# A change to a kernel

A Trainium2 kernel in raw Bass for eight cores. Each change is traced through the code before it is run; then its result is given, and at the end why.

## The inputs

From the reference program:

~~~python
D_MODEL = 1024
BATCH = 8
SEQ = 4096
DEPTH = 1
DEC_BATCH = 128
DEC_SEQ = 8
PAST_LEN = 16384
PAGE_SIZE = 128
MIX_WIDTH = D_MODEL
HG_WIDTH = MIX_WIDTH // 2
HG_EXPAND = 128
HG_HEADS = HG_WIDTH // HG_EXPAND
HG_DK = HG_EXPAND
HG_DV = HG_WIDTH // HG_HEADS
HG_CHUNK = 32
SWA_WIDTH = MIX_WIDTH - HG_WIDTH
SWA_HEAD_DIM = 64
SWA_Q_HEADS = SWA_WIDTH // SWA_HEAD_DIM
SWA_KV_HEADS = 2
SWA_GROUP = SWA_Q_HEADS // SWA_KV_HEADS
WINDOW = 128
SWA_SCALE = SWA_HEAD_DIM ** -0.5
D_FF = 4 * D_MODEL
EPS = 1e-6
IN_SPLITS = (HG_WIDTH, HG_WIDTH, HG_WIDTH, HG_WIDTH,
             SWA_Q_HEADS * SWA_HEAD_DIM, SWA_KV_HEADS * SWA_HEAD_DIM, SWA_KV_HEADS * SWA_HEAD_DIM)
N_IN = sum(IN_SPLITS)
kernel_name = 'hymba_hgrn2_swa_sink_decoder_step'
def setup_inputs(seed: int = 0) -> dict:
    key = jax.random.key(seed)
    ks = jax.random.split(key, 16)
    WB = min(WINDOW, PAST_LEN)
    nrm = jax.random.normal
    f32 = jnp.float32
    return {
        'x_prompt': nrm(ks[0], (BATCH, SEQ, D_MODEL), f32),
        'x_sample': nrm(ks[1], (DEC_BATCH, DEC_SEQ, D_MODEL), f32),
        'state_hgrn': 0.5 * nrm(ks[2], (DEPTH, DEC_BATCH, HG_HEADS, HG_DK, HG_DV), f32),
        'cache_swa_k': nrm(ks[3], (DEPTH, DEC_BATCH, WB, SWA_KV_HEADS, SWA_HEAD_DIM), f32),
        'cache_swa_v': nrm(ks[4], (DEPTH, DEC_BATCH, WB, SWA_KV_HEADS, SWA_HEAD_DIM), f32),
        'ln_mix': 1.0 + 0.02 * nrm(ks[5], (DEPTH, D_MODEL), f32),
        'w_in': nrm(ks[6], (DEPTH, D_MODEL, N_IN), f32) * D_MODEL ** -0.5,
        'lb_logits': 0.1 * nrm(ks[7], (DEPTH + 1, HG_HEADS * HG_DK), f32),
        'hg_norm': 1.0 + 0.02 * nrm(ks[8], (DEPTH, HG_DV), f32),
        'sinks': nrm(ks[9], (DEPTH, SWA_Q_HEADS), f32),
        'w_out': nrm(ks[10], (DEPTH, MIX_WIDTH, D_MODEL), f32) * MIX_WIDTH ** -0.5,
        'ln_mlp': 1.0 + 0.02 * nrm(ks[11], (DEPTH, D_MODEL), f32),
        'w_up': nrm(ks[12], (DEPTH, D_MODEL, D_FF), f32) * D_MODEL ** -0.5,
        'w_down': nrm(ks[13], (DEPTH, D_FF, D_MODEL), f32) * D_FF ** -0.5,
        'ln_final': 1.0 + 0.02 * nrm(ks[14], (D_MODEL,), f32),
    }
~~~

## The kernel

This version passes the check below. Parts that the changes do not touch are left out, as marked.

~~~python
import os
import numpy as np
import concourse.bass as bass
import concourse.mybir as mybir
from concourse.bass_utils import run_bass_kernel_spmd
F32 = mybir.dt.float32
BF16 = mybir.dt.bfloat16
AF = mybir.ActivationFunctionType
ALU = mybir.AluOpType
NCORES = 8
D = 1024
NT = 32
G = 4
NG = NT // G
NSLOT = 5
NCH = 24
EPS = 1e-6
W_DENSE = 0.25
W_ATT = 1.6
W_OUT = 0.6
W_WAIT = 3.0
W_SEQ = 1.2
PACE = 1.04
LEAD = 5
RIDE = 3
class Buf:
    __slots__ = ("ap", "w", "r", "al")
    def __init__(self, ap):
        self.ap = ap
        self.w = None
        self.r = {}
        self.al = ()
    def __getitem__(self, k):
        return self.ap[k]
# ... lines 35 to 40 left out
class Prog:
# ... lines 42 to 44 left out
        self.dcnt = {}
        self.E = {}
# ... lines 47 to 55 left out
    def _wait(self, e, tok):
        if tok is None:
            return
        sn, v = tok
        if e is self.E["pe"] and sn == "e_pe":
            return
        if e.waited.get(sn, 0) >= v:
            return
        e.h.wait_ge(self.sems[sn], v)
        e.waited[sn] = v
    def _deps(self, e, reads, writes):
        for b in reads:
            self._wait(e, b.w)
        for b in writes:
            self._wait(e, b.w)
            for sn, v in b.r.items():
                self._wait(e, (sn, v))
            for o in b.al:
                self._wait(e, o.w)
                for sn, v in o.r.items():
                    self._wait(e, (sn, v))
# ... lines 77 to 85 left out
    def op(self, en, fns, reads=(), writes=()):
        e = self.E[en]
        if callable(fns):
            fns = [fns]
        self._deps(e, reads, writes)
        ins = None
        for f in fns:
            ins = f(e.h)
        ins.then_inc(self.sems[e.semname], 1)
        e.n += 1
        tok = (e.semname, e.n)
        self._mark(tok, reads, writes)
        return tok
    def dma(self, out, in_, reads=(), writes=(), sem=None, q="sp"):
        e = self.E[q]
        sem = sem + "_" + q
        self.dsem(sem)
        self._deps(e, reads, writes)
        ins = e.h.dma_start(out=out, in_=in_)
        ins.then_inc(self.sems[sem], 16)
        self.dcnt[sem] += 16
        tok = (sem, self.dcnt[sem])
        self._mark(tok, reads, writes)
        return tok
    def wait_engines(self, waiters, targets):
        for wn in waiters:
            e = self.E[wn]
            for tn in targets:
                t = self.E[tn]
                if t.n > 0:
                    self._wait(e, (t.semname, t.n))
# ... lines 117 to 122 left out
    def take(self, free_shape, dt, parts=None):
# ... lines 124 to 145 left out
class NS:
    pass
def build_program(worder=None, weights=None):
    record = worder is None
    wsum = {}
    WORDER = [] if record else list(worder)
    nc = bass.Bass("TRN2", target_bir_lowering=False, dynamic_dma_scratch_size=1024)
    P = Prog(nc)
    def din(name, shape, dt=F32):
        return nc.dram_tensor(name, list(shape), dt, kind="ExternalInput").ap()
    def dout(name, shape, dt=F32):
        return nc.dram_tensor(name, list(shape), dt, kind="ExternalOutput").ap()
# ... lines 158 to 178 left out
    wbf_d = nc.dram_tensor("wbf", [NCH, 128, 4096], BF16).ap()
    final_toks = []
    def wait_final():
# ... lines 182 to 184 left out
        for sn_, v_ in mx.items():
            P._wait(P.E["sp"], (sn_, v_))
    def sb(name, free_shape, dt):
        return Buf(nc.alloc_sbuf_tensor("s_" + name, [128] + list(free_shape), dt)[:])
    C = NS()
    C.ident = sb("ident", [128], BF16)
    C.onesm = sb("onesm", [128], BF16)
# ... lines 192 to 198 stand in the diff
    C.seqmask = sb("seqmask", [16], F32)
    C.gfin = sb("gfin", [D], F32)
    C.lnmix = sb("lnmix", [8], F32)
    C.lnmlp = sb("lnmlp", [8], F32)
    C.wos = sb("wos", [8], F32)
    C.lbl = sb("lbl", [8], F32)
    C.hgn = sb("hgn", [1], F32)
    C.sinkT = sb("sinkT", [4], F32)
    C.esinkT = sb("esinkT", [4], F32)
    C.esinkB = sb("esinkB", [8], F32)
    C.dl = sb("dl", [4], F32)
    C.lb = sb("lb", [4], F32)
    C.oml = sb("oml", [4], F32)
    C.noml = sb("noml", [4], F32)
    C.homl = sb("homl", [4], F32)
    C.nhoml = sb("nhoml", [4], F32)
    C.bfm = sb("bfm", [4], F32)
    NXS = 8
    XR = nc.alloc_sbuf_tensor("XR", [128, NXS * 2048], BF16)
    xres = [Buf(XR[:, i * 2048:(i + 1) * 2048].bitcast(F32)) for i in range(NXS)]
# ... lines 219 to 224 stand in the diff
    class Cols:
        __slots__ = ("ap", "t")
        def __init__(self, ap, cut):
            self.ap = ap
            n = int(ap.shape[2])
            if cut == "cols":
                self.t = [Buf(ap[:, :, j * 128:(j + 1) * 128]) for j in range(n // 128)]
# ... lines 232 to 235 left out
    xnT = Cols(sb("xnT", [8, 512], BF16).ap, "cols")
    hnTs = [Cols(sb("hnT%d" % i, [8, 512], BF16).ap, "cols") for i in range(2)]
# ... lines 238 to 245 left out
    omT = Cols(sb("omT", [8, 512], BF16).ap, "cols")
    aT = Cols(sb("aT", [8, 512], BF16).ap, "rows")
    wring = [sb("wr%d" % i, [8, 512], BF16) for i in range(NSLOT)]
# ... lines 249 to 253 left out
    UBYTES = 37 * 1024
    U = nc.alloc_sbuf_tensor("U", [128, UBYTES // 2], BF16)
    banks = [Buf(nc.alloc_psum_tensor("pb%d" % i, [128, 512], F32)[:]) for i in range(8)]
    pfreeq = list(range(8))
    def psum():
        assert pfreeq, "out of PSUM banks"
        return banks[pfreeq.pop(0)]
    def pfree(b):
        for i, bb in enumerate(banks):
            if bb is b:
                assert i not in pfreeq
                pfreeq.append(i)
                return
        raise AssertionError("not a bank")
    def pool1(fn, writes, reads=()):
        return P.op("pool", fn, reads=reads, writes=writes)
    cl = [(C.lnmix, lnmix_d), (C.lnmlp, lnmlp_d), (C.lbl, lbl_d), (C.hgn, hgn_d), (C.sinkT, sinkT_d), (C.esinkB, sinkB_d)]
    for b, d_ in cl:
        P.dma(b.ap, d_, writes=[b], sem="cst")
    ctok = ("cst_sp", P.dcnt["cst_sp"])
    for b, _ in cl:
        b.w = ctok
    pool1(lambda e: e.memset(C.ident[:, :], 0.0), [C.ident])
    pool1(lambda e: e.affine_select(out=C.ident[:, :], in_=C.ident[:, :], pattern=[[-1, 128]], base=0,
                                    channel_multiplier=1, compare_op=ALU.not_equal, fill=1.0), [C.ident])
    pool1(lambda e: e.memset(C.onesm[:, :], 1.0 / 128.0), [C.onesm])
# ... lines 280 to 288 stand in the diff
    pool1(lambda e: e.affine_select(out=C.swm_cur[:, :], in_=C.swm_cur[:, :], pattern=[[0, 4], [1, 128]], base=0,
                                    channel_multiplier=-1, compare_op=ALU.is_ge, fill=0.0), [C.swm_cur])
    pool1(lambda e: e.memset(C.swm_prev[:, :], 1.0), [C.swm_prev])
    pool1(lambda e: e.affine_select(out=C.swm_prev[:, :], in_=C.swm_prev[:, :], pattern=[[0, 4], [-1, 128]], base=-1,
                                    channel_multiplier=1, compare_op=ALU.is_ge, fill=0.0), [C.swm_prev])
    pool1(lambda e: e.memset(C.seqmask[:, :], 1.0), [C.seqmask])
    pool1(lambda e: e.affine_select(out=C.seqmask[:, :], in_=C.seqmask[:, :], pattern=[[-8, 16]], base=0,
                                    channel_multiplier=1, compare_op=ALU.is_ge, fill=0.0), [C.seqmask])
    pool1(lambda e: e.affine_select(out=C.seqmask[:, :], in_=C.seqmask[:, :], pattern=[[8, 16]], base=7,
                                    channel_multiplier=-1, compare_op=ALU.is_ge, fill=0.0), [C.seqmask])
# ... lines 299 to 313 left out
    P.op("dve", lambda e: e.tensor_scalar(out=C.nhoml[:, :], in0=C.oml[:, :], scalar1=-0.5, scalar2=None, op0=ALU.mult),
         reads=[C.oml], writes=[C.nhoml])
    P.op("dve", lambda e: e.tensor_tensor(out=C.bfm[:, :], in0=C.lb[:, :], in1=C.homl[:, :], op=ALU.add),
         reads=[C.lb, C.homl], writes=[C.bfm])
    pool1(lambda e: e.memset(vS_all[:, :, :], 1.0), vS_t)
    pool1(lambda e: e.memset(Sall[:, :], 0.0), [SB])
    pool1(lambda e: e.memset(S_bf[:, :], 0.0), [S_bf])
    wslot_free = list(range(NSLOT))
# ... lines 322 to 332 stand in the diff
        P.dma(st.ap.rearrange("p a b -> p (a b)"), wall_d[cid][:, qi * 1024:(qi + 1) * 1024], writes=[st],
              sem="pl%d" % (qc["i"] % 4))
        qc["i"] += 1
# ... lines 336 to 360 stand in the diff
            q_cast()
# ... lines 362 to 370 stand in the diff
    def w_load(l):
        cid = WORDER[l]
        while any(q[0] == cid for q in qload + qcast):
            q_step()
        if any(wslot_free[0] == t_[1] or t_[0] == cid for t_ in stores):
            flush_stores()
# ... lines 377 to 383 stand in the diff
            qload.extend((cid, s_, qi) for qi in range(4))
            while qload and len(qcast) < 4:
                q_issue()
    def w_prefetch():
        if record:
            return
        while wslot_free and wr["next"] < len(WORDER):
            if qload and WORDER[wr["next"]] not in converted:
# ... lines 392 to 394 left out
    tk = {"i": 0, "every": 1}
    def tick():
        tk["i"] += 1
        if tk["i"] % tk["every"]:
            return
        q_step()
        for t_ in stores:
            t_[2] -= 1
# ... lines 403 to 408 stand in the diff
        if record:
            WORDER.append(cid)
        else:
            assert WORDER[u] == cid, (u, cid, WORDER[u])
        if u not in loaded:
            assert wr["next"] == u
            w_load(u)
            wr["next"] += 1
# ... lines 417 to 423 left out
    def carve():
        one = Carver(U[:, :], UBYTES)
        two = Carver(U[:, :], UBYTES)
        K = NS()
        K.sg4 = [one.take([512], F32) for _ in range(4)]
        K.gt = one.take([512], F32)
        K.kf = one.take([512], F32)
        K.bt = one.take([512], F32)
        K.Enb = one.take([512], F32)
        K.PT = [two.take([512], BF16) for _ in range(4)]
        K.ATm = two.take([512], BF16)
        K.kt_tok = two.take([512], BF16)
        K.St = two.take([512], F32)
        K.sqn = two.take([512], BF16)
        K.lnv = two.take([512], F32)
        K.rstdn = K.lnv
        K.t1 = two.take([512], BF16)
        K.dsum = two.take([512], F32)
        K.rden = K.dsum
        K.oS = two.take([512], BF16)
        K.den = two.take([8], F32)
        K.rd8 = two.take([8], F32)
        share(one, two)
        cvr = Carver(U[:, :], UBYTES, max(one.off, two.off))
        B = NS()
        B.TB = 512
        B.sample = False
        B.qtT = cvr.take([4, 512], BF16)
        B.ktT = cvr.take([4, 512], BF16)
        B.sgT = cvr.take([4, 512], BF16)
        B.qsT = cvr.take([4, 512], BF16)
# ... lines 455 to 461 stand in the diff
        T.sample = True
# ... lines 463 to 468 stand in the diff
        A.sample = False
        A.qtT = alt.take([4, 512], BF16)
        A.ktT = alt.take([4, 512], BF16)
        A.sgT = alt.take([4, 512], BF16)
# ... lines 473 to 481 stand in the diff
            for b_ in bufs:
                b_.al = tuple(cols.t)
            for c_ in cols.t:
                c_.al = c_.al + tuple(bufs)
            return bufs
        A.sg4 = over(aT, 4)
        A.G.gt, A.G.kf, A.G.bt, A.G.Enb = over(hnTs[1], 4)
        early = Carver(M[:, :], MBYTES)
        T.sg4 = [early.take([128], F32) for _ in range(4)]
        T.S0 = [sc.take([512], F32) for _ in range(4)]
        T.S0b = [sc.take([512], BF16) for _ in range(2)]
        T.ktm = [sc.take([512], BF16) for _ in range(2)]
        T.xnT = Cols(sc.take([8, 128], BF16).ap, "cols")
        T.hnT = T.xnT
        T.omT = Cols(sc.take([8, 128], BF16).ap, "cols")
        T.aT = Cols(T.omT.ap, "one")
        T.aT.t = [T.omT.t[0]] * 8
        T.xs = sc.take([D], F32)
        T.qtT = sc.take([4, 128], BF16)
        T.ktT = sc.take([4, 128], BF16)
        T.sgT = sc.take([4, 128], BF16)
        T.qsT = sc.take([4, 128], BF16)
        T.v_tok = sc.take([1, 512], BF16)
        T.dec = sc.take([64], F32)
        T.cmask = sc.take([512], BF16)
        T.smask = sc.take([128], BF16)
        T.swm_scur = sc.take([512], BF16)
        T.swm_c = sc.take([512], BF16)
        T.ckb = sc.take([4, 128], BF16)
        T.cvb = sc.take([16, 128], BF16)
        T.kcT = sc.take([16, 128], BF16)
        for b_ in T.xnT.t + T.omT.t:
# ... lines 514 to 530 left out
    def norm_pre(src):
        rs = norm_stats(src)
        assert xnb_free, "xnb ring exhausted"
        xb = xnb[xnb_free.pop(0)]
        P.op("dve", lambda e: e.tensor_scalar(out=xb[:, :], in0=src[:, :], scalar1=rs[:, 0:1], scalar2=None,
                                              op0=ALU.mult), reads=[src, rs], writes=[xb])
        return xb
    def norm_post(xb, dstT, j):
        bk = psum()
        bkb = bk.ap.bitcast(BF16)
        P.op("pe", [lambda e, k=k: e.transpose(bkb[:, k * 128:(k + 1) * 128], xb[:, k * 128:(k + 1) * 128], C.ident[:, :])
                    for k in range(8)], reads=[xb, C.ident], writes=[bk])
        P.op("dve", lambda e: e.tensor_copy(out=dstT[:, 0:8, j * 128:(j + 1) * 128],
                                            in_=bkb.rearrange("p (a b) -> p a b", a=8)), reads=[bk], writes=[dstT.t[j]])
        pfree(bk)
        for i_, b_ in enumerate(xnb):
            if b_ is xb:
                xnb_free.append(i_)
    def fm_mm(W, col0, srcT, TB, ncols=128):
        bk = psum()
        P.op("pe", [lambda e, k=k: e.matmul(bk[0:ncols, 0:TB], lhsT=W[:, k, col0:col0 + ncols], rhs=srcT[:, k, 0:TB],
                                            start=(k == 0), stop=(k == 7)) for k in range(8)],
             reads=[W] + srcT.t[0:TB // 128], writes=[bk])
        return bk
    def tm_mm(W, ncols, srcT, j):
        bk = psum()
        P.op("pe", [lambda e, k=k: e.matmul(bk[:, 0:ncols], lhsT=srcT[:, k, j * 128:(j + 1) * 128], rhs=W[:, k, 0:ncols],
                                            start=(k == 0), stop=(k == 7)) for k in range(8)],
             reads=[W, srcT.t[j]], writes=[bk])
        return bk
    def xt_load(n):
        b_ = xt[n % 2]
        P.dma(b_.ap, x_d[n * 128:(n + 1) * 128, :], writes=[b_], sem="xt%d" % (n % 2), q="pool")
# ... lines 564 to 575 stand in the diff
                if todo:
# ... lines 577 to 590 stand in the diff
            for h in range(4):
                for B, _, _ in parts:
                    dst = (B.qtT, B.sgT)[cid]
                    bk = fm_mm(W, h * 128, B.xnT, B.TB)
                    P.op("act", lambda e, h=h, bk=bk, dst=dst, B=B: e.activation(out=dst[:, h, :], in_=bk[:, 0:B.TB],
                                                                                 func=AF.Silu), reads=[bk], writes=[dst])
                    pfree(bk)
                    yield W_DENSE * B.TB / 512
            w_release(u)
        W, u = w_use(3)
# ... lines 601 to 611 left out
        for B, tiles, _ in parts:
# ... lines 613 to 622 left out
        for B, tiles, _ in parts:
            TB = B.TB
# ... lines 625 to 630 left out
            for j, n in enumerate(tiles):
                bk = tm_mm(W5, 256, B.xnT, j)
                ns = kv_slot(n)
                if n >= NT - 1:
# ... lines 635 to 637 left out
                    if B.sample:
                        final_toks.append(P.dma(ks_d[:, 120:128, :], K.sg4[0][:, 0:128], reads=[K.sg4[0]], sem="kvo"))
                        final_toks.append(P.dma(vs_d[:, 120:128, :], K.sg4[0][:, 128:256], reads=[K.sg4[0]], sem="kvo"))
                    else:
                        final_toks.append(P.dma(kp_d, K.sg4[0][:, 0:128], reads=[K.sg4[0]], sem="kvo"))
                        final_toks.append(P.dma(vp_d, K.sg4[0][:, 128:256], reads=[K.sg4[0]], sem="kvo"))
# ... lines 644 to 651 left out
    def gate(B, h):
        TB = B.TB
# ... lines 654 to 674 left out
    def hg_front(B, j):
        cs = slice(j * 128, (j + 1) * 128)
        bkA = psum()
        P.op("pe", [lambda e, h=h: e.matmul(bkA[:, h * 128:(h + 1) * 128], lhsT=B.ktT[:, h, cs], rhs=B.qtT[:, h, cs],
                                            start=True, stop=True) for h in range(4)],
             reads=[B.ktT, B.qtT], writes=[bkA])
        P.op("dve", lambda e: e.tensor_tensor(out=K.ATm[:, :], in0=bkA[:, :], in1=B.cmask[:, :], op=ALU.mult),
             reads=[bkA, B.cmask], writes=[K.ATm])
        pfree(bkA)
        bkT = psum()
# ... lines 685 to 691 stand in the diff
    def hg_norm_out(B, j, bkO):
        cs = slice(j * 128, (j + 1) * 128)
        bkM = psum()
        P.op("pe", lambda e: e.matmul(bkM[:, :], lhsT=C.onesm[:, :], rhs=K.sqn[:, :], start=True, stop=True),
             reads=[C.onesm, K.sqn], writes=[bkM])
        P.op("act", lambda e: e.activation(out=K.lnv[:, :], in_=bkM[:, :], func=AF.Ln, bias=C.epsc[:, 0:1]),
             reads=[bkM, C.epsc], writes=[K.lnv])
        pfree(bkM)
        P.op("act", lambda e: e.activation(out=K.rstdn[:, :], in_=K.lnv[:, :], func=AF.Exp, scale=-0.5),
             reads=[K.lnv], writes=[K.rstdn])
        P.op("dve", lambda e: e.tensor_tensor(out=K.t1[:, :], in0=bkO[:, :], in1=K.rstdn[:, :], op=ALU.mult),
             reads=[bkO, K.rstdn], writes=[K.t1])
        P.op("dve", lambda e: e.tensor_tensor(out=B.omT[:, 0:4, cs], in0=K.t1[:, :].rearrange("p (a b) -> p a b", a=4),
                                              in1=B.sgT[:, 0:4, cs], op=ALU.mult), reads=[K.t1, B.sgT],
             writes=[B.omT.t[j]])
        pfree(bkO)
# ... lines 708 to 717 left out
    def hg_state(B, j):
        nt = B.TB // 128
        cs = slice(j * 128, (j + 1) * 128)
        bkO = psum()
        fns = []
        for h in range(4):
            hs = slice(h * 128, (h + 1) * 128)
            fns.append(lambda e, h=h, hs=hs: e.matmul(bkO[:, hs], lhsT=B.v_tok[:, j, hs], rhs=K.ATm[:, hs], start=True,
                                                      stop=False))
            fns.append(lambda e, h=h, hs=hs: e.matmul(bkO[:, hs], lhsT=S_bf[:, hs], rhs=B.qtT[:, h, cs], start=False,
# ... lines 728 to 736 stand in the diff
        return bkO
    def swa_finish(B, bkO, bkD):
        dv = K.dsum[:, :].rearrange("p (s g i) -> p s g i", s=16, g=4)
        bv = bkD[:, :].rearrange("p (s g i) -> p s g i", s=16, g=4)
        P.op("dve", [lambda e, g=g: e.tensor_scalar(out=dv[:, :, g, :], in0=bv[:, :, g, :],
                                                    scalar1=C.esinkT[:, g:g + 1], scalar2=None, op0=ALU.add)
# ... lines 743 to 751 left out
    def swa_pv(kv, pts):
        bk = psum()
        fns = []
# ... lines 755 to 762 left out
        for kv, bk in enumerate(bks):
# ... lines 764 to 768 left out
        for kv, bk in enumerate(bks):
# ... lines 770 to 775 left out
    def swa_out(B, j):
        cs = slice(j * 128, (j + 1) * 128)
        bk = psum()
# ... lines 779 to 800 left out
        for r, bk in zip(kvr, bk2):
# ... lines 802 to 805 left out
        for bk in bk2:
# ... lines 807 to 815 left out
    def p3_tile_steps(B, j, n):
        cs = slice(j * 128, (j + 1) * 128)
# ... lines 818 to 834 left out
    def back_steps(parts, xn, tails):
        pend = []
        def post():
            xb0, hn0, j0 = pend.pop(0)
            norm_post(xb0, hn0, j0)
        def out_tile(B, slot, hn, j):
            if not hold:
                hold.extend([w_use(6), w_use(7)])
            for nh in range(2):
                out_mm(B, hold[nh][0], nh, j, slot)
                yield W_OUT
# ... lines 846 to 851 stand in the diff
                if i == 1:
                    next(xn, None)
# ... lines 854 to 859 stand in the diff
                        yield w
                if i == 6:
                    next(xn, None)
            if pend:
                post()
            if n == NT - 1:
# ... lines 866 to 873 stand in the diff
                for w in out_tile(Bx, sl[len(sl) - 1], hx, len(sl) - 1):
                    yield w
            for _, u in hold:
                w_release(u)
            while pend:
                yield W_WAIT
# ... lines 880 to 882 left out
        bk = psum()
# ... lines 884 to 889 left out
    def sample_masks(T):
        pool1(lambda e: e.memset(T.smask[:, :], 1.0), [T.smask])
        pool1(lambda e: e.memset(T.smask[:, :].rearrange("p (c t) -> p c t", t=8)[:, :, 0:1], 0.0), [T.smask])
        for mk, pa, pb in ((T.cmask, [[0, 4], [8, 16], [1, 8]], [[0, 4], [-8, 16], [0, 8]]),
                           (T.swm_scur, [[8, 16], [0, 4], [1, 8]], [[-8, 16], [0, 4], [0, 8]])):
            pool1(lambda e, mk=mk: e.memset(mk[:, :], 1.0), [mk])
            pool1(lambda e, mk=mk, pa=pa: e.affine_select(out=mk[:, :], in_=mk[:, :], pattern=pa, base=0,
                                                          channel_multiplier=-1, compare_op=ALU.is_ge, fill=0.0), [mk])
            pool1(lambda e, mk=mk, pb=pb: e.affine_select(out=mk[:, :], in_=mk[:, :], pattern=pb, base=0,
                                                          channel_multiplier=1, compare_op=ALU.is_ge, fill=0.0), [mk])
        pool1(lambda e: e.memset(T.swm_c[:, :], 1.0), [T.swm_c])
        pool1(lambda e: e.affine_select(out=T.swm_c[:, :], in_=T.swm_c[:, :], pattern=[[0, 64], [-1, 8]], base=-1,
                                        channel_multiplier=1, compare_op=ALU.is_ge, fill=0.0), [T.swm_c])
    def sample_caches(T):
        for c4 in range(4):
            k32, v32 = T.S0[2 * (c4 % 2)], T.S0[2 * (c4 % 2) + 1]
            for b32, src in ((k32, ck_d), (v32, cv_d)):
                P.dma(b32.ap.rearrange("p (s c) -> p s c", s=4), src[c4 * 4:(c4 + 1) * 4].rearrange("s k c -> k s c"),
                      writes=[b32], sem="sc%d" % T.S0.index(b32))
            P.op("pool", lambda e, k32=k32: e.tensor_copy(out=T.ckb[:, :, :].rearrange("p s c -> p (s c)"), in_=k32[:, :]),
                 reads=[k32], writes=[T.ckb])
            P.op("pool", lambda e, c4=c4, v32=v32: e.tensor_copy(
                out=T.cvb[:, c4 * 4:(c4 + 1) * 4, :].rearrange("p s c -> p (s c)"), in_=v32[:, :]), reads=[v32],
                 writes=[T.cvb])
            yield W_ATT
            bk = psum()
            bkb = bk.ap.bitcast(BF16)
            P.op("pe", [lambda e, i=i: e.transpose(bkb[:, i * 128:(i + 1) * 128], T.ckb[:, i, :], C.ident[:, :])
                        for i in range(4)], reads=[T.ckb, C.ident], writes=[bk])
            P.op("act", lambda e, bkb=bkb, c4=c4: e.copy(out=T.kcT[:, c4 * 4:(c4 + 1) * 4, :],
                                                         in_=bkb[:, 0:512].rearrange("p (a b) -> p a b", a=4)), reads=[bk],
# ... lines 921 to 937 stand in the diff
                  sem="sc%d" % (seq % 4))
        def stage_a(seq):
            s0 = T.S0[seq % 4]
# ... lines 941 to 956 stand in the diff
                        for h in range(4)], reads=[ktm, T.v_tok], writes=[bkP])
            return bkP
        def stage_b(seq, bkP):
            s0 = T.S0[seq % 4]
            state_step(s0[:, :], [s0], bkP, T, 16, seq)
            final_toks.append(P.dma(ss_d[seq].rearrange("h d v -> d h v"), s0.ap.rearrange("p (h v) -> p h v", h=4),
# ... lines 963 to 983 stand in the diff
            rows = slice(64 * kv, 64 * kv + 64)
            ptn = swa_st(T, rows, TS, T.qsT[rows, 0:4, 0:128].rearrange("p g (s i) -> p s g i", i=8), T.swm_scur)
            bkC = psum()
            P.op("pe", [lambda e, s=s: e.matmul(bkC[:, s * 32:(s + 1) * 32], lhsT=T.kcT[rows, s, :],
                                                rhs=T.qsT[rows, 0:4, s * 8:(s + 1) * 8], start=True, stop=True)
# ... lines 989 to 996 left out
            yield W_ATT
            fns = [lambda e: e.matmul(bO[rows, :], lhsT=vS_all[:, TS, kv * 65:kv * 65 + 64], rhs=ptn[:, :], start=True, stop=False),
                   lambda e: e.matmul(bD[rows, :], lhsT=C.ones64[:, :], rhs=ptn[:, :], start=True, stop=False)]
            for s in range(16):
                fns.append(lambda e, s=s: e.matmul(bO[rows, s * 32:(s + 1) * 32], lhsT=T.cvb[:, s, rows],
                                                   rhs=pc[:, s * 32:(s + 1) * 32], start=False, stop=(s == 15)))
            fns.append(lambda e: e.matmul(bD[rows, :], lhsT=C.ones64[:, :], rhs=pc[:, :], start=False, stop=True))
# ... lines 1004 to 1010 stand in the diff
                W, u = w_use(8 + 2 * q + rr)
                for qq in range(4):
                    fl = rr * 4 + qq
                    for B, slots, hn, _ in parts:
                        TB = B.TB
                        bk = fm_mm(W, qq * 128, hn, TB)
# ... lines 1017 to 1030 left out
            for ci, (nh, (B, slots, hn, ydst), j) in enumerate(cells):
                if nh not in Ws:
                    Ws[nh] = w_use(16 + nh * 4 + q)
                W, u = Ws[nh]
# ... lines 1035 to 1051 left out
    def p8(xs_, yd):
        if not gf["loaded"]:
            gf["loaded"] = True
            P.dma(C.gfin.ap, gfin_d, writes=[C.gfin], sem="gfin", q="pool")
# ... lines 1056 to 1059 left out
        final_toks.append(P.dma(yd, xs_.ap, reads=[xs_], sem="yx%d" % (i_[0] if i_ else NXS), q="pool"))
    def interleave(key, genA, genB, lead):
        done = {"a": 0.0, "b": 0.0}
        total = (weights or {}).get(key, {"a": 1.0, "b": 1.0})
        ok = {"a": True, "b": True}
        def step(which, gen):
            w = next(gen, None)
            tick()
            if w is None:
                ok[which] = False
            else:
                done[which] += w
        for _ in range(lead):
            step("a", genA)
        a0 = done["a"]
        while ok["a"] or ok["b"]:
            fa = (done["a"] - a0) / max(1e-6, total["a"] - a0)
            fb = done["b"] / max(1e-6, total["b"])
            if ok["b"] and (fb <= fa * PACE or not ok["a"]):
                step("b", genB)
            else:
                step("a", genA)
        wsum[key] = done
    def chain(*gens):
        for g_ in gens:
            for w in g_:
                yield w
    K, B, T, A = carve()
    def load_x(n):
        b_ = xres[n % NXS]
        P.dma(b_.ap, x_d[n * 128:(n + 1) * 128, :], writes=[b_], sem="x%d" % (n % NXS), q="pool" if n >= 2 * G else "sp")
        return b_
    def main_schedule():
        xs = {}
        def gtiles(g):
            return list(range(g * G, (g + 1) * G))
        def head(g):
            BB = A if g == 1 else B
            parts = [(BB, gtiles(g), None)]
# ... lines 1099 to 1115 stand in the diff
            if g == RIDE:
                parts.append((T, [NT], [T.xs], T.hnT))
                final_toks.append(P.dma(ks_d[:, 0:120, :], ck_d[:, 8:128, :], sem="kvc", q="pool"))
                final_toks.append(P.dma(vs_d[:, 0:120, :], cv_d[:, 8:128, :], sem="kvc", q="pool"))
            return back_steps(parts, xn, tails)
        def second(g):
# ... lines 1122 to 1124 left out
            tails = []
            for w in back(g + 1, xn, tails):
                yield w
            if g + 2 < NG:
                for _ in xn:
                    yield W_WAIT
                for k, w in enumerate(head(g + 2)):
                    yield w
                    if k % 2 == 1:
                        w = next(tails[0], None)
                        if w is not None:
# ... lines 1136 to 1141 stand in the diff
                yield w
        xs[0] = [load_x(n) for n in gtiles(0)]
        w_prefetch()
        xs[1] = [load_x(n) for n in gtiles(1)]
        xbs = []
        for j in range(G):
            xbs.append(norm_pre(xs[0][j]))
# ... lines 1149 to 1165 stand in the diff
            parts = [(B, xs[g], hnTs[g % 2], y_d[g * G * 128:(g + 1) * G * 128, :])]
            if g == RIDE:
                parts.append((T, [T.xs], T.hnT, ys_d))
            interleave(g, mlp_steps(parts), second(g), LEAD if g + 1 < NG else 0)
    main_schedule()
    wait_final()
    P.wait_engines(["sp"], ["act", "dve", "pool", "pe"])
# ... lines 1173 to 1215 left out
def kernel(x_prompt, x_sample, state_hgrn, cache_swa_k, cache_swa_v, ln_mix, w_in, lb_logits, hg_norm, sinks,
# ... lines 1217 to 1219 left out
    _, _, steps = build_program()
    _, order, _ = build_program(weights=steps)
    nc, _, _ = build_program(worder=order, weights=steps)
    res = run_bass_kernel_spmd(nc, in_maps, core_ids=list(range(NCORES)))
    R = res.results
    y_prompt = np.stack([R[c]["y"] for c in range(NCORES)], axis=0).reshape(8, 4096, D)
    y_sample = np.concatenate([R[c]["ys"].reshape(16, 8, D) for c in range(NCORES)], axis=0)
    sp = np.stack([R[c]["sp"] for c in range(NCORES)], axis=0)[None]
# ... lines 1228 to 1233 left out
    return tuple(np.ascontiguousarray(o, dtype=np.float32) for o in out)
~~~

## The check

Each version is built for the chip and then run in the instruction-level simulator with its race detector on. The run must end, and the outputs must be finite and agree with the reference within bounds. A version can fail by a data race, a semaphore race, a deadlock, NaN or inf, wrong values, a read of memory that it has not written, or a refusal by the build. The simulator fills memory that was never written with NaN and refuses most reads of bytes that still belong to an earlier tile.

## Change 1, to the kernel above

~~~diff
--- before.py
+++ after.py
@@ -192,7 +192,6 @@
     C.ones64 = sb("ones64", [64], BF16)
     C.mhalf = sb("mhalf", [1], F32)
     C.epsc = sb("epsc", [1], F32)
-    C.cmask = sb("cmask", [512], BF16)
     C.smask = sb("smask", [512], BF16)
     C.swm_cur = sb("swm_cur", [512], BF16)
     C.swm_prev = sb("swm_prev", [512], BF16)
@@ -219,6 +218,14 @@
     xt = [sb("xt%d" % i, [D], F32) for i in range(2)]
     xnb = [sb("xnb%d" % i, [D], BF16) for i in range(3)]
     xnb_free = [0, 1, 2]
+    cq = []
+    for b_ in xt:
+        cv_ = b_.ap.bitcast(BF16).rearrange("p (q a b) -> p q a b", q=2, a=2)
+        two_ = [Buf(cv_[:, i, :, :]) for i in range(2)]
+        for t_ in two_:
+            t_.al = (b_,)
+        b_.al = tuple(two_)
+        cq.extend(two_)
     junk = sb("junk", [D], BF16)
     NST = 8
     stat = [(sb("ssq%d" % i, [1], F32), sb("tv%d" % i, [1], F32), sb("rs%d" % i, [1], F32)) for i in range(NST)]
@@ -280,9 +287,6 @@
     pool1(lambda e: e.memset(C.ones64[:, :], 1.0), [C.ones64])
     pool1(lambda e: e.memset(C.mhalf[:, :], -0.5), [C.mhalf])
     pool1(lambda e: e.memset(C.epsc[:, :], EPS), [C.epsc])
-    pool1(lambda e: e.memset(C.cmask[:, :], 1.0), [C.cmask])
-    pool1(lambda e: e.affine_select(out=C.cmask[:, :], in_=C.cmask[:, :], pattern=[[0, 4], [1, 128]], base=0,
-                                    channel_multiplier=-1, compare_op=ALU.is_ge, fill=0.0), [C.cmask])
     pool1(lambda e: e.memset(C.smask[:, :], 1.0), [C.smask])
     pool1(lambda e: e.memset(C.smask[:, :].rearrange("p (c t) -> p c t", t=128)[:, :, 0:1], 0.0), [C.smask])
     pool1(lambda e: e.memset(C.swm_cur[:, :], 1.0), [C.swm_cur])
@@ -322,11 +326,11 @@
     loaded = {}
     wr = {"next": 0, "use": 0}
     converted = set()
-    wbfb = [Buf(None) for _ in range(NCH)]
+    wbfb = [[Buf(None) for _ in range(4)] for _ in range(NCH)]
     stores = []
     qload = []
     qcast = []
-    qc = {"i": 0}
+    qc = {"i": 0, "c": 0, "conv": False}
     def q_issue():
         cid, s_, qi = qload.pop(0)
         st = stg32[qc["i"] % 4]
@@ -336,25 +340,31 @@
         qcast.append((cid, s_, qi, st))
     def q_cast():
         cid, s_, qi, st = qcast.pop(0)
-        slot = wring[s_]
         sc = C.lnmix if cid < 6 else (C.wos if cid < 8 else (C.lnmlp if cid < 16 else None))
         en = ("act", "dve")[qi % 2]
+        if s_ is None:
+            dst = cq[qc["c"] % 4]
+            qc["c"] += 1
+            dap = dst.ap
+        else:
+            dst = wring[s_]
+            dap = dst[:, 2 * qi:2 * qi + 2, :]
         if sc is not None:
             if en == "act":
-                fns = [lambda e, k=k: e.activation(out=slot[:, 2 * qi + k, :], in_=st[:, k, :], func=AF.Identity,
+                fns = [lambda e, k=k: e.activation(out=dap[:, k, :], in_=st[:, k, :], func=AF.Identity,
                                                    scale=sc[:, 2 * qi + k:2 * qi + k + 1]) for k in range(2)]
             else:
-                fns = [lambda e, k=k: e.tensor_scalar(out=slot[:, 2 * qi + k, :], in0=st[:, k, :],
+                fns = [lambda e, k=k: e.tensor_scalar(out=dap[:, k, :], in0=st[:, k, :],
                                                       scalar1=sc[:, 2 * qi + k:2 * qi + k + 1], scalar2=None,
                                                       op0=ALU.mult) for k in range(2)]
-            P.op(en, fns, reads=[st, sc], writes=[slot])
+            P.op(en, fns, reads=[st, sc], writes=[dst])
+        elif en == "act":
+            P.op(en, lambda e: e.copy(out=dap, in_=st[:, :, :]), reads=[st], writes=[dst])
         else:
-            if en == "act":
-                P.op(en, lambda e: e.copy(out=slot[:, 2 * qi:2 * qi + 2, :], in_=st[:, :, :]), reads=[st], writes=[slot])
-            else:
-                P.op(en, lambda e: e.tensor_copy(out=slot[:, 2 * qi:2 * qi + 2, :], in_=st[:, :, :]), reads=[st],
-                     writes=[slot])
-        if qi == 3:
+            P.op(en, lambda e: e.tensor_copy(out=dap, in_=st[:, :, :]), reads=[st], writes=[dst])
+        if s_ is None:
+            stores.append([cid, None, 2, qi, dst, (qc["c"] - 1) % 4])
+        elif qi == 3:
             stores.append([cid, s_, 2])
     def q_step():
         if qcast:
@@ -362,9 +372,14 @@
         if qload and len(qcast) < 4:
             q_issue()
     def store(one):
-        cid, s_, _ = one
-        P.dma(wbf_d[cid], wring[s_].ap.rearrange("p a b -> p (a b)"), reads=[wring[s_]], writes=[wbfb[cid]],
-              sem="ws%d" % s_)
+        cid, s_ = one[0], one[1]
+        if s_ is None:
+            qi, dst, ci = one[3:]
+            P.dma(wbf_d[cid][:, qi * 1024:(qi + 1) * 1024], dst.ap.rearrange("p a b -> p (a b)"), reads=[dst],
+                  writes=[wbfb[cid][qi]], sem="cs%d" % ci)
+        else:
+            P.dma(wbf_d[cid], wring[s_].ap.rearrange("p a b -> p (a b)"), reads=[wring[s_]], writes=wbfb[cid],
+                  sem="ws%d" % s_)
     def flush_stores():
         while stores:
             store(stores.pop(0))
@@ -377,7 +392,7 @@
         s_ = wslot_free.pop(0)
         loaded[l] = s_
         if cid in converted:
-            P.dma(wring[s_].ap.rearrange("p a b -> p (a b)"), wbf_d[cid], reads=[wbfb[cid]], writes=[wring[s_]],
+            P.dma(wring[s_].ap.rearrange("p a b -> p (a b)"), wbf_d[cid], reads=wbfb[cid], writes=[wring[s_]],
                   sem="wr%d" % s_)
         else:
             converted.add(cid)
@@ -403,6 +418,14 @@
         while stores and stores[0][2] <= 0:
             store(stores.pop(0))
         w_prefetch()
+        if qc["conv"] and not qload and not record:
+            for cid in WORDER[wr["next"]:]:
+                if cid not in converted:
+                    converted.add(cid)
+                    qload.extend((cid, None, qi) for qi in range(4))
+                    break
+            while qload and len(qcast) < 4:
+                q_issue()
     def w_use(cid):
         u = wr["use"]
         wr["use"] += 1
@@ -455,7 +478,7 @@
         B.v_tok = cvr.take([4, 512], BF16)
         B.dec = cvr.take([64], F32)
         B.xnT, B.omT, B.aT = xnT, omT, aT
-        B.smask, B.cmask = C.smask, C.cmask
+        B.smask, B.cmask = C.smask, C.swm_cur
         sc = Carver(M[:, :], MBYTES)
         T = NS()
         T.TB = 128
@@ -463,6 +486,8 @@
         B.sg4 = K.sg4
         B.G = K
         T.G = K
+        T.kt = sb("ktS", [512], BF16)
+        B.kt = K.kt_tok
         alt = Carver(M[:, :], MBYTES, stg_cv.off)
         A = NS()
         A.TB = 512
@@ -473,9 +498,10 @@
         A.qsT = alt.take([4, 512], BF16)
         A.v_tok = alt.take([4, 512], BF16)
         A.dec = alt.take([64], F32)
-        A.xnT, A.omT, A.aT = xnT, omT, aT
-        A.smask, A.cmask = C.smask, C.cmask
+        A.xnT, A.omT, A.aT = hnTs[0], omT, aT
+        A.smask, A.cmask = C.smask, C.swm_cur
         A.G = NS()
+        A.kt = K.kt_tok
         def over(cols, n):
             cv = Carver(cols.ap.rearrange("p a b -> p (a b)"), 8192)
             bufs = [cv.take([512], F32) for _ in range(n)]
@@ -564,12 +590,12 @@
         return b_
     def xnorm_steps(B, src, nxt):
         for j in range(B.TB // 128):
-            xb = norm_pre(src[j])
+            xb = norm_pre(src(j))
             yield W_WAIT
             norm_post(xb, B.xnT, j)
             nxt(j)
             yield W_OUT
-    def head_steps(parts):
+    def head_steps(parts, first=None):
         todo = [(h, B) for h in range(4) for B, _, _ in parts]
         def next_gates():
             for _ in parts:
@@ -577,14 +603,17 @@
                     h, B = todo.pop(0)
                     gate(B, h)
         W, u = w_use(2)
-        for h in range(4):
-            for B, _, _ in parts:
-                bk = fm_mm(W, h * 128, B.xnT, B.TB)
-                dst = B.sg4[h]
-                P.op("act", lambda e, bk=bk, B=B, dst=dst: e.activation(out=dst[:, 0:B.TB], in_=bk[:, 0:B.TB], func=AF.Tanh,
-                                                                        scale=0.5), reads=[bk], writes=[dst])
-                pfree(bk)
-                yield W_DENSE * B.TB / 512
+        for h, B in [(h, p_[0]) for h in range(4) for p_ in parts] if first is None else \
+                [(h, p_[0]) for p_ in parts for h in range(4)]:
+            bk = fm_mm(W, h * 128, B.xnT, B.TB)
+            dst = B.sg4[h]
+            P.op("act", lambda e, bk=bk, B=B, dst=dst: e.activation(out=dst[:, 0:B.TB], in_=bk[:, 0:B.TB], func=AF.Tanh,
+                                                                    scale=0.5), reads=[bk], writes=[dst])
+            pfree(bk)
+            if first is not None and B is parts[0][0]:
+                next(first, None)
+                next(first, None)
+            yield W_DENSE * B.TB / 512
         w_release(u)
         for cid in (0, 1):
             W, u = w_use(cid)
@@ -685,7 +714,7 @@
         bkTb = bkT.ap.bitcast(BF16)
         P.op("pe", [lambda e, h=h: e.transpose(bkTb[:, h * 128:(h + 1) * 128], B.ktT[:, h, cs], C.ident[:, :])
                     for h in range(4)], reads=[B.ktT, C.ident], writes=[bkT])
-        P.op("act", lambda e: e.copy(out=K.kt_tok[:, :], in_=bkTb[:, 0:512]), reads=[bkT], writes=[K.kt_tok])
+        P.op("act", lambda e: e.copy(out=B.kt[:, :], in_=bkTb[:, 0:512]), reads=[bkT], writes=[B.kt])
         pfree(bkT)
     def hg_square(bkO):
         P.op("act", lambda e: e.activation(out=K.sqn[:, :], in_=bkO[:, :], func=AF.Square), reads=[bkO], writes=[K.sqn])
@@ -728,9 +757,9 @@
                                                       stop=True))
         P.op("pe", fns, reads=[B.v_tok, K.ATm, S_bf, B.qtT], writes=[bkO])
         bkP = psum()
-        P.op("pe", [lambda e, hs=slice(h * 128, (h + 1) * 128): e.matmul(bkP[:, hs], lhsT=K.kt_tok[:, hs],
+        P.op("pe", [lambda e, hs=slice(h * 128, (h + 1) * 128): e.matmul(bkP[:, hs], lhsT=B.kt[:, hs],
                                                                          rhs=B.v_tok[:, j, hs], start=True, stop=True)
-                    for h in range(4)], reads=[K.kt_tok, B.v_tok], writes=[bkP])
+                    for h in range(4)], reads=[B.kt, B.v_tok], writes=[bkP])
         state_step(Sall[:, :], [SB], bkP, B, nt, j)
         P.op("act", lambda e: e.copy(out=S_bf[:, :], in_=Sall[:, :]), reads=[SB], writes=[S_bf])
         hg_square(bkO)
@@ -846,6 +875,10 @@
             pend.append((norm_pre(slot), hn, j))
         hold = []
         B, tiles, slots, hn = parts[0]
+        ride = len(parts) > 1
+        if ride:
+            s_front, s_states, s_norm, s_local = sample_attention(parts[1][0])
+            s_gen = s_states()
         for j, n in enumerate(tiles):
             prev = out_tile(B, slots[j - 1], hn, j - 1) if j > 0 else iter(())
             for i, w in enumerate(p3_tile_steps(B, j, n)):
@@ -854,6 +887,11 @@
                     if n >= 2 * G:
                         slots[j] = load_x(n)
                 yield w
+                if ride:
+                    if i == 5 and j == 0:
+                        s_front()
+                    elif i != 5 and next(s_gen, None) is not None:
+                        yield W_SEQ
                 if i in (2, 3, 4):
                     w = next(prev, None)
                     if w is not None:
@@ -866,8 +904,12 @@
                 final_toks.append(P.dma(sp_d.rearrange("h d v -> d h v"), Sall[:, :].rearrange("p (h v) -> p h v", h=4),
                                         reads=[SB], sem="spo"))
         last = len(tiles) - 1
-        if len(parts) > 1:
-            for w in sample_steps(parts[1][0]):
+        if ride:
+            for w in s_gen:
+                yield w
+            s_norm()
+            yield W_ATT
+            for w in s_local():
                 yield w
         def tail():
             for Bx, _, sl, hx in parts:
@@ -921,17 +963,16 @@
                  writes=[T.kcT])
             pfree(bk)
             yield W_ATT
-    def sample_steps(T):
+    def sample_attention(T):
         TS = kv_slot(NT)
-        for w in sample_caches(T):
-            yield w
-        hg_front(T, 0)
-        yield W_ATT
-        bkO = psum()
-        P.op("pe", [lambda e, h=h: e.matmul(bkO[:, h * 128:(h + 1) * 128], lhsT=T.v_tok[:, 0, h * 128:(h + 1) * 128],
-                                            rhs=K.ATm[:, h * 128:(h + 1) * 128], start=(h == 0), stop=False,
-                                            skip_group_check=True) for h in range(4)],
-             reads=[T.v_tok, K.ATm], writes=[bkO])
+        st = NS()
+        def front():
+            hg_front(T, 0)
+            st.bkO = psum()
+            P.op("pe", [lambda e, h=h: e.matmul(st.bkO[:, h * 128:(h + 1) * 128], lhsT=T.v_tok[:, 0, h * 128:(h + 1) * 128],
+                                                rhs=K.ATm[:, h * 128:(h + 1) * 128], start=(h == 0), stop=False,
+                                                skip_group_check=True) for h in range(4)],
+                 reads=[T.v_tok, K.ATm], writes=[st.bkO])
         def load(seq):
             s0 = T.S0[seq % 4]
             P.dma(s0.ap.rearrange("p (h v) -> p h v", h=4), st_d[seq].rearrange("h d v -> d h v"), writes=[s0],
@@ -941,16 +982,16 @@
             s0b = T.S0b[seq % 2]
             ktm = T.ktm[seq % 2]
             P.op("act", lambda e: e.copy(out=s0b[:, :], in_=s0[:, :]), reads=[s0], writes=[s0b])
-            P.op("dve", lambda e: e.tensor_scalar(out=ktm[:, :], in0=K.kt_tok[:, :], scalar1=C.seqmask[:, seq:seq + 1],
-                                                  scalar2=None, op0=ALU.mult), reads=[K.kt_tok, C.seqmask], writes=[ktm])
+            P.op("dve", lambda e: e.tensor_scalar(out=ktm[:, :], in0=T.kt[:, :], scalar1=C.seqmask[:, seq:seq + 1],
+                                                  scalar2=None, op0=ALU.mult), reads=[T.kt, C.seqmask], writes=[ktm])
         def stage_p(seq):
             s0b = T.S0b[seq % 2]
             ktm = T.ktm[seq % 2]
-            P.op("pe", [lambda e, h=h: e.matmul(bkO[:, h * 128 + seq * 8:h * 128 + (seq + 1) * 8],
+            P.op("pe", [lambda e, h=h: e.matmul(st.bkO[:, h * 128 + seq * 8:h * 128 + (seq + 1) * 8],
                                                 lhsT=s0b[:, h * 128:(h + 1) * 128],
                                                 rhs=T.qtT[:, h, seq * 8:(seq + 1) * 8], start=False, stop=True,
                                                 skip_group_check=True)
-                        for h in range(4)], reads=[s0b, T.qtT], writes=[bkO])
+                        for h in range(4)], reads=[s0b, T.qtT], writes=[st.bkO])
             bkP = psum()
             P.op("pe", [lambda e, hs=slice(h * 128, (h + 1) * 128): e.matmul(bkP[:, hs], lhsT=ktm[:, hs],
                                                                              rhs=T.v_tok[:, 0, hs], start=True, stop=True)
@@ -963,21 +1004,23 @@
                                     reads=[s0], sem="sn%d" % (seq % 4), q="pool"))
             if 0 < seq < 13:
                 load(seq + 3)
-        for seq in range(4):
-            load(seq)
-        stage_a(0)
-        yield W_ATT
-        for seq in range(16):
-            if seq + 1 < 16:
-                stage_a(seq + 1)
-            bkP = stage_p(seq)
+        def states():
+            for w in sample_caches(T):
+                yield w
+            for seq in range(4):
+                load(seq)
+            stage_a(0)
             yield W_SEQ
-            stage_b(seq, bkP)
-            yield W_SEQ
-        hg_square(bkO)
-        yield W_ATT
-        hg_norm_out(T, 0, bkO)
-        yield W_ATT
+            for seq in range(16):
+                if seq + 1 < 16:
+                    stage_a(seq + 1)
+                stage_b(seq, stage_p(seq))
+                yield W_SEQ
+        def norm():
+            hg_square(st.bkO)
+            hg_norm_out(T, 0, st.bkO)
+        return front, states, norm, lambda: sample_local(T, TS)
+    def sample_local(T, TS):
         bO = psum()
         bD = psum()
         for kv in range(2):
@@ -1004,7 +1047,7 @@
             P.op("pe", fns, reads=[vS_t[TS], ptn, pc, T.cvb, C.ones64], writes=[bO, bD])
             yield W_ATT
         swa_finish(T, bO, bD)
-        yield W_WAIT
+        yield W_ATT
     def mlp_steps(parts):
         for q in range(4):
             for rr in range(2):
@@ -1099,17 +1142,17 @@
             if g == RIDE:
                 parts.append((T, [NT], None))
             return head_steps(parts)
+        xq = []
         def xnorms(g):
             t0 = g * G
-            src = [xt_load(t0), xt_load(t0 + 1)]
             if g == RIDE:
                 P.dma(T.xs.ap, xs_d, writes=[T.xs], sem="xsm", q="pool")
                 sample_masks(T)
             def nxt(j):
-                if j + 2 < G:
-                    src.append(xt_load(t0 + j + 2))
-            gen = xnorm_steps(B, src, nxt)
-            return chain(gen, xnorm_steps(T, [T.xs], lambda j: None)) if g == RIDE else gen
+                if t0 + j + 2 < NT:
+                    xq.append(xt_load(t0 + j + 2))
+            gen = xnorm_steps(B, lambda j: xq.pop(0), nxt)
+            return chain(gen, xnorm_steps(T, lambda j: T.xs, lambda j: None)) if g == RIDE else gen
         def back(g, xn, tails):
             BB = A if g == 1 else B
             parts = [(BB, gtiles(g), xs[g], hnTs[g % 2])]
@@ -1136,6 +1179,14 @@
                             yield W_OUT
             for w in tails[0]:
                 yield w
+        def second_norms():
+            q_ = [norm_pre(xs[1][0]), norm_pre(xs[1][1])]
+            yield W_OUT
+            for j in range(G):
+                norm_post(q_.pop(0), A.xnT, j)
+                if j + 2 < G:
+                    q_.append(norm_pre(xs[1][j + 2]))
+                yield W_OUT
         def start_tail(tails):
             yield W_WAIT
             for w in tails[0]:
@@ -1149,17 +1200,20 @@
             if j > 0:
                 norm_post(xbs.pop(0), xnT, j - 1)
         norm_post(xbs.pop(0), xnT, G - 1)
-        for k, _ in enumerate(head(0)):
+        tk["every"] = 2
+        for _ in head_steps([(B, gtiles(0), None), (A, gtiles(1), None)],
+                            second_norms()):
             tick()
-            if k in (20, 22, 24):
-                xbs.append(norm_pre(xs[1][len(xbs)]))
-        for j in range(G):
-            norm_post(xbs.pop(0), xnT, j)
-            if j == 0:
-                xbs.append(norm_pre(xs[1][3]))
         tk["every"] = 2
+        qc["conv"] = True
         tails = []
-        interleave("p", head(1), chain(back(0, iter(()), tails), start_tail(tails)), 1)
+        for _ in chain(back(0, iter(()), tails), start_tail(tails)):
+            tick()
+        qc["conv"] = False
+        while qload or qcast:
+            q_step()
+        flush_stores()
+        xq.extend([xt_load(2 * G), xt_load(2 * G + 1)])
         for g in range(NG):
             if g + 2 < NG:
                 xs[g + 2] = [None] * G
~~~

### Trace

1. The hunks in order.
 - `C.cmask` (1024 bytes a partition) and its Pool fills go; B and A take `C.swm_cur`.
 - `cq` is new: four bf16 views of 2048 bytes over the two `xt` buffers, linked through `al`.
 - `wbfb` becomes four Bufs per chunk; `qc` gains `c` and `conv`.
 - `q_cast` writes a slot or `cq[c % 4]`, and appends one store entry per quarter for the latter. `store` has a quarter form on `cs0`..`cs3`.
 - `w_load` reads all four quarter Bufs; `tick` queues chunks with `s_ = None` while `conv` is on.
 - `T.kt` is a new 1024-byte buffer; A and B keep `K.kt_tok`. `A.xnT` becomes `hnTs[0]`.
 - `xnorm_steps` takes a function, and `xq` holds prefetched x tiles.
 - `head_steps` takes `first`, and the two first heads run together.
 - Sample attention is split into front, states, norm and local, and is interleaved with the prompt tiles.
 - The prologue runs the double head, then `back(0)` with `conv`, then a drain, `flush_stores` and two `xt_load`s.

2. Is the mask the same? `swm_cur` is filled with 1.0 and selected with `pattern=[[0, 4], [1, 128]]`, base 0, multiplier -1, `is_ge`. The removed `cmask` had exactly these values. The printed fill of `swm_cur` stands before the first head. The values are equal.

3. Are the `cq` shapes right? `xt` holds 1024 fp32 = 4096 bytes, or 2048 bf16, split q=2, a=2, b=512. Each view is [128, 2, 512]. `dap[:, k, :]` for k=0,1 fits it, and the slot form `dst[:, 2*qi:2*qi+2, :]` covers the same chunk rows as before. The DRAM columns `qi*1024:(qi+1)*1024` match slot layout [8, 512] at row 2*qi. ACT and DVE both may write SBUF bf16.

4. Do `cq` and `xt` exclude each other? A write of a `cq` Buf goes through its `al` to `xt`, and `xt_load` goes through `b_.al` to both views, waiting their writer and readers. The first loads come after `flush_stores()`, so the store DMAs stand in `r`. No unordered access here.

5. Does `A.xnT = hnTs[0]` collide? `second_norms` writes it and the A half of the double head reads it through `srcT.t`. `back(0)` writes its output norms to `hnTs[0]` only after the head generator is exhausted, and the tile Bufs carry the PE reads. `A.G` lies over `hnTs[1]` and `A.sg4` over `aT`, both linked by `over`; `back(1)` comes later. The tile count of the K/V ring is in lines left out.

6. Does the sample split lose `kt`? `s_front()` runs at j=0, i=5 and writes `T.kt`; `stage_a` reads it. On later prompt tiles `hg_front(B, j)` writes only `K.kt_tok`. `K.ATm` is consumed by the `st.bkO` matmuls inside `front`. The bank `st.bkO` stays held until `norm()`, while `psum()` would assert on exhaustion. The first group starts with `start=(h == 0)`; by the Trainium skill's PSUM page this clears the bits of the bank, and the later heads overwrite clear columns and then accumulate. `stage_p` follows `front` since `sample_caches` alone gives more steps than the few before i=5 of tile 0.

7. Can a `cq` slot be cast into again before its store is issued? The store is not part of the cast. It is a list entry `[cid, None, 2, qi, dst, ci]`, and `Buf.r` knows nothing of it until `store` calls `P.dma`. In an ordinary tick: `q_step()` casts one quarter, all counts fall by one (2 to 1), and the previous quarter's entry reaches 0 and is stored. After each tick one entry is pending. With ring size 4, this path alone is safe: the fifth cast finds its slot's store issued and waits for it.

8. Next, the drain after `back(0)`: `qc["conv"] = False`, then `while qload or qcast: q_step()`, then `flush_stores()`. `q_step` never stores. How many quarters are outstanding? A tick with `qcast` = 4 and `qload` = 1 casts one, issues one, leaving 4 and 0. The `conv` block then adds four: 4 + 4 = 8. The following ticks leave 7, 6, 5, and the next goes to 4 and back to 8. So while unconverted chunks remain, the drain casts 5 to 8 quarters, with one more store entry already pending.

9. Might every chunk be converted by then, so the drain is short? There are 24 chunks. Heads use 0 to 5, and five slots hold the next ones, so about 13 chunks = 52 quarters are left. `tk["every"] = 2` gives one cast for two steps. `back(0)` has four tiles with at least seven steps each plus two `W_OUT` steps each and a tail: at least 36 steps, so 18 casts or somewhat more. Exhausting 52 quarters and the slot backlog would take over 100 steps. The exact step count lies in left-out lines, but the printed structure is well below that. The backlog of slot quarters is at most about 8 to 12 and precedes the `cq` quarters in the FIFO, so the tail of the queue is `cq` work.

10. Run the least drain. Pending: quarter a in slot 0. The drain casts b, c, d, e, f into slots 1, 2, 3, 0, 1. The cast of e waits only for the earlier write of slot 0 and readers already recorded; the store of a is not among them. `flush_stores()` then stores a from slot 0, which holds e, and b from slot 1, which holds f. With 8 outstanding, five quarters are lost. The waits order the casts and the stores' reads of these views, so no data race appears on these SBUF bytes; DRAM simply receives another quarter's weights under a's name.

11. Who reads them? Their `cid` is in `converted`, so `w_load` fetches `wbf_d[cid]` for every later use. The quarters are 256 of 1024 contraction rows of a projection chunk, used by all prompt groups and the sample. The data is finite bf16. The same lack of flush sits in `w_load`'s loop `while any(q[0] == cid ...): q_step()`, whose flush comes after the casts.

12. A second effect: the flush puts two stores in flight on one `cs` semaphore, for example values 16k and 16(k+1). The load of the first chunk waits for 16k. The Trainium skill's DMA page says two DMAs in flight that share one semaphore can satisfy the lower wait early. Whether another chain (Pool `xt_load`, DVE, PE, slot release) orders the second increment before that wait depends on loop positions in left-out lines. It is possible, not certain.

13. The forecast: the masks, the aliases and the sample split close. The drain overwrites `cq` quarters before their stores on every schedule, giving finite but wrong MLP weights. A shared `cs` semaphore is the rival and ranks below it.

Verdict before the run: it gives wrong values (chance of passing: 8 in 100).

### Result

The version failed with a semaphore race.

~~~text
SemaphoreRace: SP (I-2006) waits for semaphore $123 cs0_sp >= 48, which can be met by SP (I-1936) (incremented it to 48) and also by SP (I-1943) (incremented it to 64): on hardware the wait may pass after either.
~~~

## Trying a fix

Steps 10 and 12 found it: unstored quarters of one `cq` slot leave I-1936 (`cs0_sp` to 48) and I-1943 (to 64) unordered before I-2006's wait for 48. `q_cast` must issue a slot's pending store before recasting; this covers the drain, `w_load` and `tick`.

~~~diff
--- before.py
+++ after.py
@@ -344,4 +344,6 @@
         en = ("act", "dve")[qi % 2]
         if s_ is None:
+            while any(t_[1] is None and t_[5] == qc["c"] % 4 for t_ in stores):
+                store(stores.pop(0))
             dst = cq[qc["c"] % 4]
             qc["c"] += 1
~~~

The cast now finds the earlier store among its slot's readers and waits for it. The next store waits for that cast, so the increment to 64 follows the one to 48, and no quarter is overwritten. Entries leave in list order, each after its cast, so no circular wait arises, and no buffer is added. The remaining risk is a second fault in the double head or the sample split, which the first report may have hidden. Chance of passing: 85 in 100.

The patched version passed the check.

The pass confirms that storing a view's pending entry before its next cast removes the race, and the outputs agree with the reference; the patched version was not run on a chip. It cures the fault at the one place through which the drain, `w_load` and `tick` all cast. Older entries at the head of `stores` may now be issued before their count runs out, and the new cast waits for its view's store. The printed code shows no other place to mend.

## Why change 1 failed

The deciding rule is in the message and the Trainium skill's DMA page: two DMAs in flight on one semaphore can fill the lower wait early. A chip is exposed to that, and the premature cast also replaces weights before their store. Before the change only ring slots were stored, and `w_load` flushed when `wslot_free[0] == t_[1]`, before a slot was cast into again.

The trace in hindsight. Step 12 had the mechanism, but called it "possible, not certain" and left it to unseen loop positions. The printed lines give two stores with nothing between their increments, and a load that waits for the lower count. Pool's `xt_load` waits do not by themselves hold SP. Whether other engines carry them to SP before that load rests on lines left out, and the message shows that they do not in time.

Step 13 ranked the faults wrongly. The overwritten weights show only when outputs are compared after the run, whereas the detector objects at the wait. A race met on the way comes before wrong values, even if the values are certain.

The count in steps 8 to 10 recounts correctly: nine entries over four views lose five quarters when eight are outstanding and one is pending. No run shows that fault alone. The patched version has neither fault, because `store(stores.pop(0))` runs before the view is cast again. Step 7 was right for the ordinary tick, as it said; step 11 named the same gap in `w_load`.

To carry over. When deferred stores share a small ring of buffers and semaphores, check each drain for two stores on one semaphore and for a later wait on the lower count. The higher increment is safe there if it is ordered after that wait, or after the increments that the wait counts. Rank a semaphore race at such a wait ahead of wrong values from the same drain.
